# Splitting the last low-half weight subtraction over two engines, with a new order of the output-projection and early modulation matmuls

A Trainium2 kernel in raw Bass, reviewed for correctness before it was run.

## The reference

~~~python
import jax, jax.numpy as jnp
from jax import lax
import numpy as np
D_MODEL = 1024
BATCH = 1
SEQ = 128
DEPTH = 1
DEC_BATCH = 1
DEC_SEQ = 256
PAST_LEN = 128
GRID_W = 64
POOL_WIDTH = 512
POOL_GROUPS = 4
POOL_GROUP_DIM = POOL_WIDTH // POOL_GROUPS
POOL_WINDOWS = (2, 4, 8, 16)
MLSTM_HEADS = 4
MLSTM_HEAD_DIM = 128
MLSTM_WIDTH = MLSTM_HEADS * MLSTM_HEAD_DIM
MIX_WIDTH = POOL_WIDTH + MLSTM_WIDTH
N_DIR = 2
GATE_COLS = N_DIR * 2 * MLSTM_HEADS
IN_COLS = POOL_WIDTH + 4 * MLSTM_WIDTH + GATE_COLS
CHUNK = 64
N_EXPERTS = 64
TOP_K = 6
N_EXPERT_GROUPS = 8
TOPK_GROUPS = 4
EXPERT_DIM = 256
SHARED_DIM = 256
ROUTED_SCALE = 2.5
N_MOD = 6
EPS = 1e-6
kernel_name = "hybrid_pool_mlstm_moe_flow_step"
def rmsnorm(x, g):
    xf = x.astype(jnp.float32)
    y = xf * lax.rsqrt(jnp.mean(xf * xf, axis=-1, keepdims=True) + EPS)
    return y * g.astype(jnp.float32)
def box_mean(x, w, axis):
    n = x.shape[axis]
    xf = x.astype(jnp.float32)
    pad = [(0, 0)] * x.ndim
    pad[axis] = (1, 0)
    cs = jnp.pad(jnp.cumsum(xf, axis=axis), pad)
    idx = jnp.arange(n)
    lo = jnp.clip(idx - w // 2, 0, n)
    hi = jnp.clip(idx + w - w // 2, 0, n)
    s = jnp.take(cs, hi, axis=axis) - jnp.take(cs, lo, axis=axis)
    shape = [1] * x.ndim
    shape[axis] = n
    cnt = (hi - lo).astype(jnp.float32).reshape(shape)
    return s / cnt
def pool_mixer(u, w_pool, pool_scale, grid):
    B, T, _ = u.shape
    ug = u.astype(jnp.float32).reshape(B, T, POOL_GROUPS, POOL_GROUP_DIM)
    diffs = []
    for g, w in enumerate(POOL_WINDOWS):
        xg = ug[:, :, g, :]
        if grid:
            rows = T // GRID_W
            x2 = xg.reshape(B, rows, GRID_W, POOL_GROUP_DIM)
            mean = box_mean(box_mean(x2, w, 1), w, 2).reshape(B, T, POOL_GROUP_DIM)
        else:
            mean = box_mean(xg, w, 1)
        diffs.append(mean - xg)
    d = jnp.stack(diffs, axis=2)
    y = jnp.einsum("btgc,gce->btge", d, w_pool).reshape(B, T, POOL_WIDTH)
    return y * pool_scale
def mlstm_scan(q, k, v, log_i, log_f, C0, n0, m0):
    B, H, T, Dh = q.shape
    nc = T // CHUNK
    def chunks(a):
        return jnp.moveaxis(a.reshape(a.shape[:2] + (nc, CHUNK) + a.shape[3:]), 2, 0)
    causal = jnp.tril(jnp.ones((CHUNK, CHUNK), dtype=bool))
    def step(carry, xs):
        C, n, m = carry
        qc, kc, vc, ai, lf = xs
        b = jnp.cumsum(lf, axis=-1)
        d_intra = jnp.where(causal, b[..., :, None] - b[..., None, :] + ai[..., None, :], -jnp.inf)
        m_inter = b + m[..., None]
        m_t = jnp.maximum(m_inter, jnp.max(d_intra, axis=-1))
        w_inter = jnp.exp(m_inter - m_t)
        p = jnp.exp(d_intra - m_t[..., None]) * jnp.einsum("bhtd,bhsd->bhts", qc, kc)
        num = w_inter[..., None] * jnp.einsum("bhtd,bhde->bhte", qc, C) + jnp.einsum("bhts,bhse->bhte", p, vc)
        den = w_inter * jnp.einsum("bhtd,bhd->bht", qc, n) + jnp.sum(p, axis=-1)
        h = num / jnp.maximum(jnp.abs(den), jnp.exp(-m_t))[..., None]
        b_last = b[..., -1]
        g = b_last[..., None] - b + ai
        m_new = jnp.maximum(b_last + m, jnp.max(g, axis=-1))
        w_c = jnp.exp(b_last + m - m_new)
        kw = jnp.exp(g - m_new[..., None])[..., None] * kc
        C_new = w_c[..., None, None] * C + jnp.einsum("bhsd,bhse->bhde", kw, vc)
        n_new = w_c[..., None] * n + jnp.sum(kw, axis=2)
        return (C_new, n_new, m_new), h
    carry0 = (C0.astype(jnp.float32), n0.astype(jnp.float32), m0.astype(jnp.float32))
    (C, n, m), h = lax.scan(step, carry0, (chunks(q), chunks(k), chunks(v), chunks(log_i), chunks(log_f)))
    h = jnp.moveaxis(h, 0, 2).reshape(B, H, T, Dh)
    return h, C, n, m
def mlstm_mixer(q, k, v, o, gate_pre, b_gate, C0, n0, m0):
    B, T, _ = q.shape
    def heads(a):
        return a.astype(jnp.float32).reshape(B, T, MLSTM_HEADS, MLSTM_HEAD_DIM).transpose(0, 2, 1, 3)
    qh = heads(q)
    kh = heads(k) * (MLSTM_HEAD_DIM ** -0.5)
    vh = heads(v)
    pre = gate_pre.astype(jnp.float32).reshape(B, T, N_DIR, 2, MLSTM_HEADS) + b_gate.astype(jnp.float32)
    pre = pre.transpose(0, 2, 3, 4, 1)
    log_i = pre[:, :, 0]
    log_f = jax.nn.log_sigmoid(pre[:, :, 1])
    h_f, Cf, nf, mf = mlstm_scan(qh, kh, vh, log_i[:, 0], log_f[:, 0], C0[:, 0], n0[:, 0], m0[:, 0])
    rev = lambda a: jnp.flip(a, axis=2)
    h_b, Cb, nb, mb = mlstm_scan(rev(qh), rev(kh), rev(vh), rev(log_i[:, 1]), rev(log_f[:, 1]),
                                 C0[:, 1], n0[:, 1], m0[:, 1])
    h = (h_f + rev(h_b)).transpose(0, 2, 1, 3).reshape(B, T, MLSTM_WIDTH)
    y = jax.nn.sigmoid(o.astype(jnp.float32)) * h
    return y, jnp.stack([Cf, Cb], axis=1), jnp.stack([nf, nb], axis=1), jnp.stack([mf, mb], axis=1)
def moe(h, w_router, b_router, w_expert_gu, w_expert_down, w_shared_gu, w_shared_down):
    T = h.shape[0]
    s = jax.nn.sigmoid(jnp.einsum("td,de->te", h, w_router.astype(jnp.float32)))
    biased = s + b_router.astype(jnp.float32)
    grouped = biased.reshape(T, N_EXPERT_GROUPS, N_EXPERTS // N_EXPERT_GROUPS)
    gscore = jnp.sum(lax.top_k(grouped, 2)[0], axis=-1)
    _, gidx = lax.top_k(gscore, TOPK_GROUPS)
    gmask = jnp.sum(jax.nn.one_hot(gidx, N_EXPERT_GROUPS, dtype=jnp.float32), axis=1)
    emask = jnp.repeat(gmask, N_EXPERTS // N_EXPERT_GROUPS, axis=1)
    masked = jnp.where(emask > 0, biased, -jnp.inf)
    _, eidx = lax.top_k(masked, TOP_K)
    sel = jnp.take_along_axis(s, eidx, axis=-1)
    wts = sel / jnp.sum(sel, axis=-1, keepdims=True) * ROUTED_SCALE
    combine = jnp.sum(jax.nn.one_hot(eidx, N_EXPERTS, dtype=jnp.float32) * wts[..., None], axis=1)
    gu = jnp.einsum("td,edf->tef", h, w_expert_gu)
    act = jax.nn.silu(gu[..., :EXPERT_DIM]) * gu[..., EXPERT_DIM:] * combine[..., None]
    routed = jnp.einsum("tef,efd->td", act, w_expert_down)
    gs = h @ w_shared_gu
    shared = (jax.nn.silu(gs[..., :SHARED_DIM]) * gs[..., SHARED_DIM:]) @ w_shared_down
    return routed + shared
def layer(x, mod, grid, C0, n0, m0, g_pre_mix, w_in, b_gate, w_pool, pool_scale, w_out, g_post_mix,
          g_pre_ffn, w_router, b_router, w_expert_gu, w_expert_down, w_shared_gu, w_shared_down, g_post_ffn):
    B, T, D = x.shape
    shift_a, scale_a, gate_a, shift_f, scale_f, gate_f = [mod[:, i][:, None, :] for i in range(N_MOD)]
    h = rmsnorm(x, g_pre_mix) * (1.0 + scale_a) + shift_a
    z = h @ w_in
    u = z[..., :POOL_WIDTH]
    o0 = POOL_WIDTH
    q = z[..., o0:o0 + MLSTM_WIDTH]
    k = z[..., o0 + MLSTM_WIDTH:o0 + 2 * MLSTM_WIDTH]
    v = z[..., o0 + 2 * MLSTM_WIDTH:o0 + 3 * MLSTM_WIDTH]
    o = z[..., o0 + 3 * MLSTM_WIDTH:o0 + 4 * MLSTM_WIDTH]
    gate_pre = z[..., o0 + 4 * MLSTM_WIDTH:]
    y_pool = pool_mixer(u, w_pool, pool_scale, grid)
    y_ml, C, n, m = mlstm_mixer(q, k, v, o, gate_pre, b_gate, C0, n0, m0)
    mix = jnp.concatenate([y_pool, y_ml], axis=-1) @ w_out
    x = x + gate_a * rmsnorm(mix, g_post_mix)
    h = rmsnorm(x, g_pre_ffn) * (1.0 + scale_f) + shift_f
    f = moe(h.reshape(B * T, D), w_router, b_router, w_expert_gu, w_expert_down,
            w_shared_gu, w_shared_down).reshape(B, T, D)
    x = x + gate_f * rmsnorm(f, g_post_ffn)
    return x, C, n, m
def setup_inputs(seed: int = 0) -> dict:
    key = jax.random.key(seed)
    ks = jax.random.split(key, 26)
    D = D_MODEL
    H, Dh = MLSTM_HEADS, MLSTM_HEAD_DIM
    def nrm(k, shape, s):
        return jax.random.normal(k, shape, jnp.float32) * s
    def gain(k):
        return 1.0 + nrm(k, (DEPTH, D), 0.05)
    b_i = nrm(ks[0], (DEPTH, N_DIR, 1, H), 0.1)
    b_f = 3.0 + 3.0 * jax.random.uniform(ks[1], (DEPTH, N_DIR, 1, H), jnp.float32)
    return {
        "x_prompt": nrm(ks[2], (BATCH, SEQ, D), 1.0),
        "x_sample": nrm(ks[3], (DEC_BATCH, DEC_SEQ, D), 1.0),
        "state_C": nrm(ks[4], (DEC_BATCH, DEPTH, N_DIR, H, Dh, Dh), 0.3),
        "state_n": nrm(ks[5], (DEC_BATCH, DEPTH, N_DIR, H, Dh), 0.3),
        "state_m": nrm(ks[6], (DEC_BATCH, DEPTH, N_DIR, H), 1.0),
        "c": nrm(ks[7], (DEC_BATCH, D), 1.0),
        "c_ctx": nrm(ks[8], (D,), 1.0),
        "w_ada": nrm(ks[9], (DEPTH, D, N_MOD * D), 0.5 * D ** -0.5),
        "b_ada": nrm(ks[10], (DEPTH, N_MOD * D), 0.1),
        "g_pre_mix": gain(ks[11]),
        "w_in": nrm(ks[12], (DEPTH, D, IN_COLS), D ** -0.5),
        "b_gate": jnp.concatenate([b_i, b_f], axis=2),
        "w_pool": nrm(ks[13], (DEPTH, POOL_GROUPS, POOL_GROUP_DIM, POOL_GROUP_DIM), POOL_GROUP_DIM ** -0.5),
        "pool_scale": 1.0 + nrm(ks[14], (DEPTH, POOL_WIDTH), 0.1),
        "w_out": nrm(ks[15], (DEPTH, MIX_WIDTH, D), MIX_WIDTH ** -0.5),
        "g_post_mix": gain(ks[16]),
        "g_pre_ffn": gain(ks[17]),
        "w_router": nrm(ks[18], (DEPTH, D, N_EXPERTS), D ** -0.5),
        "b_router": nrm(ks[19], (DEPTH, N_EXPERTS), 0.01),
        "w_expert_gu": nrm(ks[20], (DEPTH, N_EXPERTS, D, 2 * EXPERT_DIM), D ** -0.5),
        "w_expert_down": nrm(ks[21], (DEPTH, N_EXPERTS, EXPERT_DIM, D), EXPERT_DIM ** -0.5),
        "w_shared_gu": nrm(ks[22], (DEPTH, D, 2 * SHARED_DIM), D ** -0.5),
        "w_shared_down": nrm(ks[23], (DEPTH, SHARED_DIM, D), SHARED_DIM ** -0.5),
        "g_post_ffn": gain(ks[24]),
    }
def reference(x_prompt, x_sample, state_C, state_n, state_m, c, c_ctx, w_ada, b_ada, g_pre_mix, w_in,
              b_gate, w_pool, pool_scale, w_out, g_post_mix, g_pre_ffn, w_router, b_router, w_expert_gu,
              w_expert_down, w_shared_gu, w_shared_down, g_post_ffn):
    B_ctx = x_prompt.shape[0]
    B_lat = x_sample.shape[0]
    xp = x_prompt.astype(jnp.float32)
    xs = x_sample.astype(jnp.float32)
    zC = jnp.zeros((B_ctx, N_DIR, MLSTM_HEADS, MLSTM_HEAD_DIM, MLSTM_HEAD_DIM), jnp.float32)
    zn = jnp.zeros((B_ctx, N_DIR, MLSTM_HEADS, MLSTM_HEAD_DIM), jnp.float32)
    zm = jnp.zeros((B_ctx, N_DIR, MLSTM_HEADS), jnp.float32)
    new_C, new_n, new_m = [], [], []
    for l in range(DEPTH):
        wts = (g_pre_mix[l], w_in[l], b_gate[l], w_pool[l], pool_scale[l], w_out[l], g_post_mix[l],
               g_pre_ffn[l], w_router[l], b_router[l], w_expert_gu[l], w_expert_down[l],
               w_shared_gu[l], w_shared_down[l], g_post_ffn[l])
        mod_ctx = (jax.nn.silu(c_ctx.astype(jnp.float32)) @ w_ada[l] + b_ada[l]).reshape(1, N_MOD, D_MODEL)
        mod_lat = (jax.nn.silu(c.astype(jnp.float32)) @ w_ada[l] + b_ada[l]).reshape(B_lat, N_MOD, D_MODEL)
        xp, Cc, nc_, mc = layer(xp, mod_ctx, False, zC, zn, zm, *wts)
        new_C.append(Cc)
        new_n.append(nc_)
        new_m.append(mc)
        xs, _, _, _ = layer(xs, mod_lat, True, state_C[:, l], state_n[:, l], state_m[:, l], *wts)
    new_state_C = jnp.stack(new_C, axis=1)
    new_state_n = jnp.stack(new_n, axis=1)
    new_state_m = jnp.stack(new_m, axis=1)
    return (xp, xs, new_state_C, new_state_n, new_state_m)
_drawn_inputs = setup_inputs
def setup_inputs(seed=0):
    import zlib
    import numpy as np
    out = dict(_drawn_inputs(seed))
    spreads = {}
    factors = {'g_post_ffn': 4.048}
    for name, (base, spread) in spreads.items():
        noise = np.random.default_rng([zlib.crc32(name.encode()), seed]).standard_normal(out[name].shape)
        drawn = base * np.exp(spread * noise) if base else spread * noise
        out[name] = __import__('jax').numpy.asarray(drawn.astype(out[name].dtype))
    for name, factor in factors.items():
        out[name] = (out[name] * factor).astype(out[name].dtype)
    return out
~~~

## The kernel before

This version passed the check below.

Parts that the change does not touch are left out, as marked.

~~~python
from contextlib import ExitStack
import numpy as np
import concourse.bass as bass
from concourse import mybir
P = 128
D = 1024
NC = D // P
T_CTX, T_LAT = 128, 256
T = T_CTX + T_LAT
NT = T // P
GRID_W = 64
WINDOWS = (2, 4, 8, 16)
H = 4
DH = 128
DV = DH + 1
MW = H * DH
NE = 64
NG = 8
TOPK = 6
TOPG = 4
F = 256
CAP = 64
EPS = 1e-6
ROUTED_SCALE = 2.5
NEG = -1e30
BIG = 1e30
FAR = 4096.0
BLOCK = 32
SLOTS = 5
PSLOTS = 4
RING = 8
BATCH = 4
FIXED = 6
TRIPLES = 3
SINGLES = 23
FIRST_SINGLE = NE - SINGLES
ROUNDS = -(-(T - BLOCK) // CAP)
N_OVER = (T * TOPK) // (BLOCK + 1) + 1
N_OVER += -N_OVER % 4
N_TAB = NE + N_OVER + 2
OVER_PAIRS = N_OVER // 2
LIFT = float(1 << 20)
# ... lines 43 to 73 left out
PLAN = plan()
GROUPS = len(PLAN)
LOADS = [r for g in PLAN for r, _, _ in g]
BATCHES = [[0, 1, 2]] + [list(range(k, min(k + BATCH, GROUPS))) for k in range(3, GROUPS, BATCH)]
NB = len(BATCHES)
BATCH_OF = [(b, j) for b, groups in enumerate(BATCHES) for j in range(len(groups))]
ENDS = [groups[-1] + 1 for groups in BATCHES]
# ... lines 81 to 84 left out
ALU = mybir.AluOpType
ACT = mybir.ActivationFunctionType
AX = mybir.AxisListType
C_IDENT = 0
C_TRI = C_IDENT + P
C_ONES = C_TRI + P
C_MASK = C_ONES + P
C_IOTA = C_MASK + 2 * P
C_RANK = C_IOTA + P
C_INDEX = C_RANK + 1
C_ROUND = C_INDEX + 1
C_KEY = C_ROUND + ROUNDS
C_END = C_KEY + NE
# ... lines 98 to 124 left out
class Chain:
    def __init__(self, engine, semaphore, count=0):
        self.engine, self.semaphore, self.count = engine, semaphore, count
    def add(self, instruction):
        instruction.then_inc(self.semaphore, 1)
        self.count = self.count + 1
    def wait(self):
        self.engine.wait_ge(self.semaphore, self.count)
    def link(self, instruction):
        self.add(instruction)
        self.wait()
def build_layer(nc, t_in, t_out):
    with ExitStack() as ctx:
# ... lines 138 to 150 left out
        def sem(name):
            return ctx.enter_context(nc.semaphore(name))
# ... lines 153 to 195 left out
        BC = region(24576)
        Z = region(49152)
# ... lines 198 to 261 left out
        R = BC
# ... lines 263 to 288 left out
        psum = ctx.enter_context(nc.psum_tensor("psum", [P, 8 * 512], F32))
# ... lines 290 to 309 left out
        gT_done, gT_ready, em_ready, ktok_done, ktok_ready = (
            sem("gT_done"), sem("gT_ready"), sem("em_ready"), sem("ktok_done"), sem("ktok_ready"))
        w_hi_ready, w_lo_ready, half_used = sem("w_hi_ready"), sem("w_lo_ready"), sem("half_used")
        th_ready, tl_ready, mhi_ready = sem("th_ready"), sem("tl_ready"), sem("mhi_ready")
        dT_done, dT_ready, yp_done, yp_ready = sem("dT_done"), sem("dT_ready"), sem("yp_done"), sem("yp_ready")
# ... lines 315 to 317 left out
        pv_done, nd_ready, unit_ready, kw_ready, c_ready = (
            sem("pv_done"), sem("nd_ready"), sem("unit_ready"), sem("kw_ready"), sem("c_ready"))
        yml_ready, mT_done, mT_ready, mods_out, mods_final = (
            sem("yml_ready"), sem("mT_done"), sem("mT_ready"), sem("mods_out"), sem("mods_final"))
        bc_in = [sem("bc_ctx_in"), sem("bc_lat_in")]
        wo_done, msq, tn_ready, x1_ready, xsq, hp_ready, hi_ready, lo_ready = (
# ... lines 324 to 342 left out
        mod_dram = nc.dram_tensor("mod_rows", [2, 12, 512], F32).ap()
        x_dram = nc.dram_tensor("x_mid", [P, NT, D], F32).ap()
        def rows_to_dram(engine, m, first, end, semaphore):
            engine.dma_start(mod_dram[m, first:end, :].rearrange("i (j x) -> j i x", j=4), modrow[m:m + 97:32, first:end, :])\
                .then_inc(semaphore, 16)
        def row_from_dram(engine, dst, m, first, semaphore):
            engine.dma_start(dst, mod_dram[m:m + 1, first:first + 2, :].rearrange("m i x -> m (i x)").broadcast_to([P, D]))\
                .then_inc(semaphore, 16)
        w_ada = t_in["w_ada"][0].rearrange("(p c) n -> p c n", c=NC)
# ... lines 352 to 357 left out
        COL = {"u": 0, "q": MW, "k": 2 * MW, "v": 3 * MW, "o": 4 * MW}
        order = ["a0", "a2", "q", "a1", "a3", "a4", "a5", "k", "v", "a6", "a7", "o", "u", "a8", "a9",
                 "w0", "w1", "a10", "a11", "s"]
        chunk = {name: i for i, name in enumerate(order)}
        PRE = len(order) // PSLOTS
        assert len(order) % PSLOTS == 0 and chunk["s"] % PSLOTS == PSLOTS - 1
        def pre(s):
            return PRE if s < PSLOTS else 0
        def loads_of(s):
            return len(range(s, NE, SLOTS))
# ... lines 368 to 378 left out
        def dn_base(s):
            return 1 if s == PSLOTS - 1 else 0
        z_units = ([("q", i) for i in range(H)] + [("k", i) for i in range(H)] + [("v", i) for i in range(NT)]
                   + [("o", i) for i in range(NT)] + [("u", i) for i in range(NT)])
        by_act = [n for n, (w, _) in enumerate(z_units) if w in "qkou"]
        by_dve = [n for n, (w, _) in enumerate(z_units) if w == "v"]
        ends = {n: w for n, (w, _) in enumerate(z_units) if n + 1 == len(z_units) or z_units[n + 1][0] != w}
        def wait_chunk(engine, name):
            engine.wait_ge(gu_used[chunk[name] % PSLOTS], chunk[name] // PSLOTS + 1)
        def wait_unit(engine, n):
            if n in ends:
                wait_chunk(engine, ends[n])
            else:
                engine.wait_ge(z_done, n + 1 - sum(m < n for m in ends))
        def z_bank(n):
            w, i = z_units[n]
            return (1, 2, 0, 7)[i] if w == "q" else 2 + i
        def before(n):
            same = [m for m in range(n) if z_bank(m) == z_bank(n)]
            return same[-1] if same else None
        SPLIT = [(w, half) for w in ("q", "k", "v", "o", "u", "w0", "w1") for half in range(2)]
        PARTS = ((0, 2), (2, 4), (4, 6), (6, 8))
        ON_ACT = (3, 7)
        def half_free(engine, k):
            if k >= 2:
                w, half = SPLIT[k - 2]
                if half == 0:
                    engine.wait_ge(half_used, k // 2)
                else:
                    wait_chunk(engine, w)
        def low(engine, k):
            w, half = SPLIT[k]
            s = chunk[w] % PSLOTS
            cs = slice(4 * half, 4 * half + 4)
            engine.wait_ge(w_hi_ready, k + 1)
            engine.tensor_tensor(w_lo[s][:, cs, :], w_gu[s][:, cs, :], w_hi[half][:, :, :].bitcast(F32), ALU.subtract)\
                .then_inc(w_lo_ready, 1)
        def three(t, out, lhs, rhs, start, stop):
            t.matmul(out, lhs[0], rhs[0], start=start, stop=False)
            t.matmul(out, lhs[0], rhs[1], start=False, stop=False)
            return t.matmul(out, lhs[1], rhs[0], start=False, stop=stop)
        SH_BANK = [0, 2, 4]
        STEPS = 9
        def natural(d, tile):
            if d == 0:
                return slice(P * tile, P * tile + P)
            first = T_CTX - 1 if tile == 0 else T - 1 - P * (tile - 1)
            last = first - P
            return slice(first, last if last >= 0 else None, -1)
        def blocks(d):
            return [(0, 0), (1, 1), (1, 2) if d == 0 else (2, 1), (2, 2)]
        def products(t, n):
            h, d = divmod(n, 2)
            row = H * d + h
            if n >= 1:
                t.wait_ge(c_ready, n)
            for i in range(1, NT):
                ins = t.matmul(bank(7, DV * (i - 1), DV * i), qT[:, h, P * i:P * i + P], c0n[:, row, :],
                               start=True, stop=True)
            t.wait_ge(kw_ready, n + 1)
            t.matmul(bank(7, 2 * DV, 3 * DV), kw[n % 2][:, :], v1[:, 0, h, :], start=True, stop=True).then_inc(state_done, 1)
            t.wait_ge(p_ready, n + 1)
            if n >= 1:
                t.wait_ge(pv_read, 2 * n)
            pt = p_t[n % 2]
# ... lines 444 to 453 left out
        HALF = (slice(0, NC // 2), slice(NC // 2, NC))
        HALVED_FIRST, HALVED_LAST = 2 * SLOTS, NE - len(PLAN[-1]) - len(PLAN[-2])
# ... lines 456 to 463 left out
        OVER_STEP = BATCHES[NB - 2][0]
# ... lines 465 to 476 left out
        def columns_of(b, c):
            first = unit[b][c, 0]
            steps = [unit[b][c, g] - first for g in (1, 2)]
            assert all(unit[b][c, g] == first + sum(d for n, d in enumerate(steps) if g >> n & 1)
                       for g in range(len(BATCHES[b])))
            if len(BATCHES[b]) == 3:
                return hgT[:, :, :].rearrange("p (g c) q -> p c g q", c=NC)[:, c, 0:3, :], False
            at_bit = [slice(None) if 1 << (4 - n) in steps else first >> (4 - n) & 1 for n in range(5)]
            return bits[:, at_bit[0], at_bit[1], at_bit[2], at_bit[3], at_bit[4], :], steps == sorted(steps)
        def found_after(k):
# ... lines 487 to 490 left out
        def _(sp):
# ... lines 492 to 494 left out
            def constants_of_mixer():
# ... lines 496 to 503 left out
                sp.dma_start(b_router[:, :], t_in["b_router"][0:1, :].broadcast_to([P, NE])).then_inc(router_in, 16)
            issued = ["a0", "a2", "q", "a1", "a3", "q", "a4", "k", "v", "a5", "a6", "o", "a7"] + order[chunk["u"]:]
            for turn, name in enumerate(issued):
                i = chunk[name]
                s = i % PSLOTS
                if i >= PSLOTS:
                    sp.wait_ge(gu_used[s], i // PSLOTS)
                if name == "q" and "q" in issued[turn + 1:]:
                    sp.dma_start(w_gu[s][:, 0:NC // 2, :], chunk_source(name)[:, 0:NC // 2, :]).then_inc(q_in, 16)
                    continue
                if name == "q":
                    sp.dma_start(w_gu[s][:, NC // 2:NC, :], chunk_source(name)[:, NC // 2:NC, :]).then_inc(gu_in[s], 16)
                    continue
                sp.dma_start(w_gu[s][:, :, :], chunk_source(name)).then_inc(gu_in[s], 16)
                if name == "a6":
                    constants_of_mixer()
                if name == "s":
                    wait_chunk(sp, "w1")
                    sp.dma_start(w_dn[s][:, :, :], w_sdn).then_inc(dn_in[s], 16)
            for e in (0, 1, 2, 4, 3):
                if e < PSLOTS:
                    sp.wait_ge(gu_used[e], PRE)
                else:
# ... lines 527 to 531 left out
                for h in HALF:
                    sp.dma_start(w_gu[e][:, h, :], w_egu[e, :, h, :]).then_inc(gu_half(e, h), 16)
                if not dn_base(e):
                    sp.dma_start(w_dn[e][:, :, :], w_edn[e]).then_inc(dn_in[e], 16)
# ... lines 536 to 598 left out
        def _(a):
# ... lines 600 to 612 left out
            def high(k):
# ... lines 614 to 617 left out
                else:
                    a.wait_ge(gu_in[i % PSLOTS], 16 * (i // PSLOTS + 1))
                half_free(a, k)
                a.activation(w_hi[half][:, :, :], w_gu[i % PSLOTS][:, 4 * half:4 * half + 4, :], ACT.Copy)\
                    .then_inc(w_hi_ready, 1)
            high(0)
            def shifted(c):
                for m, (lo, hi) in enumerate(((0, T_CTX), (T_CTX, T))):
                    a.activation(hT[:, c, lo:hi], psum[:, T * c + lo:T * c + hi], ACT.Identity,
                                 bias=modT[:, 0, c, m:m + 1], scale=modT[:, 1, c, m:m + 1]).then_inc(h1_act, 1)
            def high_tokens(first, end):
                here = [c for c in range(end) if c in ON_ACT]
                a.wait_ge(h1_dve, 2 * (end - len(here)))
                if here:
                    a.wait_ge(h1_act, 2 * len(here))
# ... lines 633 to 743 left out
            def norm_mix(i):
                if i < NT - 1:
                    a.wait_ge(wo_done, i + 1)
                else:
                    wait_chunk(a, "w1")
                own.link(a.activation(junk[:, :], bank(2 * i, 0, 1024), ACT.Square, accum_out=sum_sq[:, i:i + 1]))
                a.activation(sum_sq[:, i:i + 1], sum_sq[:, i:i + 1], ACT.Sqrt, bias=eps, scale=1.0 / D)\
# ... lines 751 to 867 left out
        def _(v):
# ... lines 869 to 911 left out
            def shifted(c):
                if c + 1 in ON_ACT:
                    v.wait_ge(h1_act, 2 * ON_ACT.index(c + 1) + 2)
                for m, (lo, hi) in enumerate(((0, T_CTX), (T_CTX, T))):
                    v.tensor_scalar(hT[:, c, lo:hi], psum[:, T * c + lo:T * c + hi], modT[:, 1, c, m:m + 1],
# ... lines 917 to 929 left out
            def ada_sums(i, c_first=0, c_end=NC):
# ... lines 931 to 933 left out
                if c_first == 0:
                    v.wait_ge(gu_in[s], 16 * (n // PSLOTS + 1))
                    if i >= 6:
                        wait_chunk(v, f"a{i - 1}")
# ... lines 938 to 981 left out
            SEG = ((0, T_CTX), (T_CTX, T))
            for lo, hi in SEG:
                own.add(v.tensor_tensor_scan(g_b[:, lo:hi], g_lf[:, lo:hi], g_lf[:, lo:hi], 0.0, ALU.add, ALU.bypass))
            own.wait()
            own.link(v.tensor_tensor(g_u[:, :], g_in[:, :], g_b[:, :], ALU.subtract))
            for (lo, hi), init in zip(SEG, (0.0, m0)):
                own.add(v.tensor_tensor_scan(g_mx[:, lo:hi], g_u[:, lo:hi], g_u[:, lo:hi], init, ALU.max, ALU.max))
# ... lines 989 to 1053 left out
            def probabilities(n):
# ... lines 1055 to 1060 left out
                cut = 3 if d == 0 else 2
                rest = bank(sb, P * (cut - 2), 2 * P)
                own.add(v.tensor_tensor(p_t[n % 2][:, 0:cut, :], e_t[n % 2][:, 0:cut, :],
                                        bank(sa, 0, P * cut).rearrange("p (b t) -> p b t", b=cut), ALU.mult))
                v.tensor_tensor(p_t[n % 2][:, cut:4, :], e_t[n % 2][:, cut:4, :],
                                rest.rearrange("p (b t) -> p b t", b=4 - cut), ALU.mult).then_inc(p_ready, 1)
            masked_maxima(0)
            masked_maxima(1)
# ... lines 1069 to 1078 left out
            for i in range(NT):
                v.wait_ge(mhi_ready, i + 1)
                v.tensor_tensor(tT_lo[:, 4:8, P * i:P * i + P], bank(6 + i % 2).rearrange("p (h t) -> p h t", h=H),
                                tT_hi[1][:, :, P * i:P * i + P].bitcast(F32), ALU.subtract).then_inc(mT_ready, 1)
            def bcast(k, i):
                return bc[:, k + 3 * (i > 0), :]
            def mix_normed(i):
                v.wait_ge(msq, i + 1)
                own.link(v.reciprocal(rstd[:, i:i + 1], sum_sq[:, i:i + 1]))
                v.wait_ge(bc_in[min(i, 1)], 48)
                if i:
                    v.wait_ge(x1_ready, i)
                v.scalar_tensor_tensor(tn[:, :], bank(2 * i, 0, 1024), rstd[:, i:i + 1], bcast(0, i), ALU.mult, ALU.mult)\
                    .then_inc(tn_ready, 1)
            def modulated(i):
                v.wait_ge(xsq, i + 1)
                own.link(v.reciprocal(rstd2[:, i:i + 1], sum_sq2[:, i:i + 1]))
                if i:
                    v.wait_ge(h2T_done, 2 * i)
                    v.wait_ge(hi_ready, i)
                    v.wait_ge(lo_ready, i)
                own.link(v.scalar_tensor_tensor(hp[:, :], x[:, i, :], rstd2[:, i:i + 1], bcast(1, i), ALU.mult, ALU.mult))
                v.tensor_tensor(hp[:, :], hp[:, :], bcast(2, i), ALU.add).then_inc(hp_ready, 1)
            def residual(i):
                v.wait_ge(tn_ready, i + 1)
                v.tensor_tensor(x[:, i, :], x[:, i, :], tn[:, :], ALU.add).then_inc(x1_ready, 1)
            def low_part(i):
                v.wait_ge(hi_ready, i + 1)
                v.tensor_tensor(h_lo[:, i, :, :], hp[:, :].rearrange("p (q c) -> p c q", c=NC),
                                h_hi[:, i, :, :].bitcast(F32), ALU.subtract)\
                    .then_inc(lo_ready, 1)
            mix_normed(0)
            residual(0)
            mix_normed(1)
            modulated(0)
            residual(1)
            mix_normed(2)
            low_part(0)
            modulated(1)
            ada_evac(10)
            residual(2)
            ada_evac(11)
            low_part(1)
            modulated(2)
            low_part(2)
            def sh_a(i):
                v.wait_ge(silu_ready, i + 1)
                if i:
                    v.wait_ge(aT_done, i)
                v.tensor_tensor(act_s[:, :, :].rearrange("s j q -> s q j"), sil_s[:, :].rearrange("s (q j) -> s q j", j=2),
                                bank(SH_BANK[i], F, 2 * F).rearrange("s (q j) -> s q j", j=2), ALU.mult)\
                    .then_inc(a_ready, 1)
            sh_a(0)
            v.wait_ge(prob_ready, 1)
            v.wait_ge(router_in, 32)
            own.link(v.tensor_tensor(biased[:, :, :], s_prob[:, :, :], b_router[:, :].unsqueeze(1).broadcast_to([P, NT, NE]),
                                     ALU.add))
            for i in range(NT):
                for g in range(NG):
# ... lines 1138 to 1172 left out
            def f_first(i):
                for n in range(2):
                    if (i, n) != (NT - 1, 1):
                        v.wait_ge(f_done, 2 * i + n + 1)
                    else:
                        v.wait_ge(dn_used[PSLOTS - 1], 1)
                    v.tensor_copy(f_acc[:, i, 512 * n:512 * (n + 1)], bank(5 + n)).then_inc(f_added, 1)
            sh_a(1)
# ... lines 1181 to 1189 left out
            own.link(v.tensor_copy(comb2[:, :, :, 0], comb[:, :, :]))
            own.link(v.tensor_tensor(comb2[:, :, :, 1], comb[:, :, :], comb2[:, :, :, 0].bitcast(F32), ALU.subtract))
            v.wait_ge(pos_done, 1)
            ranks = bank(3, 0, NT * NE).rearrange("p (i e) -> p i e", i=NT)
# ... lines 1194 to 1199 left out
            v.tensor_scalar(beaten[:, :], key[0:NE, :], items[0:NE, 0:1], None, ALU.is_lt).then_inc(beaten_ready, 1)
            def slots_of(e, weights, rows, column, first, width, after=None):
                own.add(v.tensor_copy(weights[:, :, 2 + 2 * column:4 + 2 * column],
                                      comb2[:, :, bass.ds(e, 1), :].rearrange("p i o w -> p i (o w)")))
                for i in range(NT):
                    dst = rows[:, i, first:first + width]
                    if after is None:
                        ins = v.tensor_scalar(dst, iota[:, 0:width], posm[:, i, bass.ds(e, 1)], None, ALU.is_equal)
# ... lines 1208 to 1212 left out
            def make_onehot(b, j):
                k = BATCHES[b][j]
                if j == 0 and b >= 2:
                    v.wait_ge(hgT_done, NC * (b - 1))
                    v.wait_ge(slots_done, ENDS[b - 2])
                for column, (r, first, n) in enumerate(PLAN[k]):
                    e = r if r < FIXED else v.value_load(table_e[0:1, r:r + 1], min_val=0, max_val=NE - 1)
                    ins = slots_of(e, token_w[:, b % 2, j, :, :], onehot[b % 2][:, :, P * j:P * j + P], column,
                                   BLOCK * first, BLOCK * n)
                    if (j, column) == (len(BATCHES[b]) - 1, len(PLAN[k]) - 1):
                        ins.then_inc(oh_ready, 1)
# ... lines 1224 to 1249 left out
            HALVES = [(0, CAP), (CAP, P)]
# ... lines 1251 to 1302 left out
            def low_y(p):
                v.wait_ge(yhi_ready, p + 1)
                v.tensor_tensor(y_lo[:, :], bank(3, 0, 1024), y_hi[:, :].bitcast(F32), ALU.subtract).then_inc(y_ready, 1)
            def f_add(p):
                for c in range(6):
# ... lines 1308 to 1317 left out
            def over_count():
                own.link(v.tensor_scalar(match[0:1, 0, 0:OVER_PAIRS], const[0:1, C_IOTA:C_IOTA + OVER_PAIRS], 2.0,
                                         index[0:1, ROUNDS - 1, NE - 1:NE], ALU.mult, ALU.is_lt))
                own.link(v.tensor_reduce(items[0:1, 2:3], match[0:1, 0, 0:OVER_PAIRS], AX.X, ALU.add))
                by_parity = match[0:1, 0, 0:OVER_PAIRS].rearrange("p (n two) -> p two n", two=2)
                own.link(v.tensor_reduce(items[0:1, 3:5], by_parity, AX.X, ALU.add))
                own.link(v.tensor_tensor(items[0:1, 3:4], items[0:1, 3:4], items[0:1, 4:5], ALU.subtract))
                own.link(v.tensor_copy(table_e[0:1, N_TAB + 1:N_TAB + 2], items[0:1, 3:4]))
                v.tensor_copy(table_e[0:1, N_TAB:N_TAB + 1], items[0:1, 2:3]).then_inc(tab_ready, 1)
# ... lines 1327 to 1395 left out
        def _(g):
            g.wait_ge(zeroed, 2)
            ada_rows = t_in["b_ada"][0].rearrange("(i j x) -> j i x", i=12, j=4)
            for m in range(2):
                g.dma_start(modrow[m:m + 97:32, :, :], ada_rows).then_inc(rows_in, 16)
                for n, name in enumerate(("g_pre_mix", "g_post_mix", "g_pre_ffn")):
                    g.dma_start(grow[m:m + 97:32, n, :, :], t_in[name][0].rearrange("(i j x) -> j i x", i=2, j=4))\
                        .then_inc(rows_in, 16)
            low(g, 0)
            g.wait_ge(gu_in[3], 16)
            g.dma_start(wgs[:, :, :], w_in[:, :, 5 * MW:5 * MW + 16]).then_inc(gate_in, 16)
            with nc.allow_non_contiguous_dma(reason="a few single gate and state values"):
                for d in range(2):
                    g.dma_start(b_gate[32 * d:32 * d + H, :], t_in["b_gate"][0, d].rearrange("g h -> h g"))\
                        .then_inc(gate_in, 16)
                    g.dma_start(m0[32 * d:32 * d + H, :], t_in["state_m"][0, 0, d].rearrange("(h o) -> h o", o=1))\
                        .then_inc(gate_in, 16)
            for k in range(1, 12):
                low(g, k)
            g.wait_ge(th_ready, len(PARTS) + 1)
            g.tensor_tensor(tT_lo[:, 0:4, :], hT[:, 0:4, :], tT_hi[0][:, :, :].bitcast(F32), ALU.subtract).then_inc(tl_ready, 1)
            g.wait_ge(mods_out, 32)
            g.wait_ge(m_out, 32)
            g.wait_ge(unit_ready, 2 * H)
            for m in range(2):
                for k, first in enumerate((4, 8, 6)):
                    row_from_dram(g, bc[:, 3 * m + k, :], m, first, bc_in[m])
            low(g, 12)
            low(g, 13)
            g.wait_ge(mods_final, 2)
            g.wait_ge(x1_ready, NT)
            g.dma_start(x_dram, x[:, :, :]).then_inc(x_saved, 16)
            g.wait_ge(grow2_ready, 1)
            for i in range(NT):
                g.tensor_scalar(token_w[:, :, :, i, 0:2].rearrange("p b j w -> p (b j) w"),
                                const[:, C_INDEX:C_INDEX + 1].unsqueeze(1).broadcast_to([P, 2 * BATCH, 2]),
                                float(P * i), None, ALU.add).then_inc(ident_ready, 1)
            for i in range(NT):
                g.tensor_scalar(iota3[:, i, :], iota, float(P * i), None, ALU.add).then_inc(iota_ready, 1)
            for m in range(2):
                rows_to_dram(g, m, 10, 12, gate_out)
            g.wait_ge(a_ready, NT + GROUPS)
            g.wait_ge(gate_out, 32)
            for m in range(2):
                row_from_dram(g, gate_rows[m][:, :], m, 10, gate_rows_in)
        @block.tensor
        def _(t):
            def ada(i):
                n = chunk[f"a{i}"]
                s = n % PSLOTS
                if i == 0:
                    t.wait_ge(sc_ready, 1)
                t.wait_ge(gu_in[s], 16 * (n // PSLOTS + 1))
                b = 6 + i % 2
                if i >= 4:
                    t.wait_ge(mod_ready, max(i - 1, 4))
                    t.wait_ge(z_act, min(i - 1, 4))
                for c in range(NC):
                    for j in range(4):
                        ins = t.matmul(bank(b, P * (i % 4), P * (i % 4) + P)[32 * j:32 * j + 32, :],
                                       scT[:, c, :], w_gu[s][:, c, P * j:P * j + P],
                                       start=(c == 0), stop=(c == NC - 1), tile_position=(0, 32 * j))
                ins.then_inc(gu_used[s], 1)
            def ada_total(i):
# ... lines 1460 to 1470 left out
                ins.then_inc(ada_summed, 1)
            ada(0)
            t.wait_ge(const_in, 16)
            for i in range(NT):
                t.wait_ge(xn_ready, i + 1)
                for c in range(NC):
                    ins = t.transpose(psum[:, T * c + P * i:T * c + P * i + P], xn[:, i, P * c:P * c + P], ident)
            ada(2)
            def modulation_T(half):
                t.wait_ge(mod_a_ready, half + 1)
                if half:
                    t.wait_ge(modT_ready, half)
                for i in (half, 2 + half):
                    ins = t.matmul(bank(6, P + 8 * i, P + 8 * i + 8), modrow[:, i, :],
                                   ident.rearrange("p (j r) -> p j r", j=4)[:, :, 0:2], start=True, stop=True)
                ins.then_inc(modT_done, 1)
            modulation_T(0)
            ada(1)
            def z_chunk(w):
                units = [n for n, (name, _) in enumerate(z_units) if name == w]
                s = chunk[w] % PSLOTS
                for half in range(2):
                    t.wait_ge(w_lo_ready, SPLIT.index((w, half)) + 1)
                    if w == "q":
                        t.wait_ge(tl_ready, 2 * half + 1)
                    for n in units:
                        i = z_units[n][1]
                        if (w, half, i) == ("q", 0, 2):
                            ada(3)
                        if (w, half, i) == ("q", 0, 3):
                            modulation_T(1)
                        prior = before(n)
                        if half == 0 and prior is not None:
                            if prior in by_act:
                                t.wait_ge(z_act, by_act.index(prior) + 1)
                            else:
                                t.wait_ge(z_dve, by_dve.index(prior) + 1)
                        for j in range(4):
                            c = 4 * half + j
                            if n == 0 and j == 2:
                                t.wait_ge(tl_ready, 2 * half + 2)
                            if w in "qk":
                                cols = slice(DH * i, DH * (i + 1))
                                ins = three(t, bank(z_bank(n), 0, T), (w_hi[half][:, j, cols], w_lo[s][:, c, cols]),
                                            (tT_hi[half][:, j, :], tT_lo[:, c, :]), c == 0, c == NC - 1)
                            else:
                                cols = slice(P * i, P * (i + 1))
                                ins = three(t, bank(z_bank(n)), (tT_hi[half][:, j, cols], tT_lo[:, c, cols]),
                                            (w_hi[half][:, j, :], w_lo[s][:, c, :]), c == 0, c == NC - 1)
                        if half:
                            ins.then_inc(gu_used[s] if n in ends else z_done, 1)
                    if half == 0:
                        ins.then_inc(half_used, 1)
            for w in "qkvou":
                if w == "k":
                    wait_chunk(t, "a4")
                z_chunk(w)
# ... lines 1528 to 1605 left out
            for n in range(2 * H):
# ... lines 1607 to 1609 left out
                if n % 2 and n // 2 + 2 < H:
                    scores(n // 2 + 2)
            def wo_step(n, half, i):
                s = chunk[f"w{n}"] % PSLOTS
                for j in range(4):
                    c = 4 * half + j
                    cols = slice(P * i, P * (i + 1))
                    ins = three(t, bank(2 * i + n), (tT_hi[half][:, j, cols], tT_lo[:, c, cols]),
                                (w_hi[half][:, j, :], w_lo[s][:, c, :]), c == 0, c == NC - 1)
                if half == 0 and i == NT - 1:
                    ins.then_inc(half_used, 1)
                elif half == 1 and i == NT - 1:
                    ins.then_inc(gu_used[s], 1)
                elif half == 1 and n == 1:
                    ins.then_inc(wo_done, 1)
            t.wait_ge(w_lo_ready, SPLIT.index(("w0", 0)) + 1)
            t.wait_ge(tl_ready, len(PARTS) + 1)
            t.wait_ge(p_ready, 2 * H)
            def mixed_T(i):
                t.wait_ge(yml_ready, i + 1)
                if i == 0:
                    t.wait_ge(unit_ready, 2 * H)
                    t.wait_ge(c_ready, 2 * H)
                if i == 2:
                    t.wait_ge(mT_ready, 1)
                for h in range(H):
                    ins = t.transpose(bank(6 + i % 2, P * h, P * h + P), hsum[:, i, DH * h:DH * (h + 1)], ident)
                ins.then_inc(mT_done, 1)
            wo_step(0, 0, 0)
            wo_step(0, 0, 1)
            mixed_T(0)
            mixed_T(1)
            wo_step(0, 0, 2)
            mixed_T(2)
            rest = [(0, 1), (1, 0), (1, 1)]
            for step in range(3 * NT):
                (n, half), i = rest[step // NT], step % NT
                if step < NT:
                    t.wait_ge(mT_ready, i + 1)
                if i == 0:
                    t.wait_ge(w_lo_ready, SPLIT.index((f"w{n}", half)) + 1)
                wo_step(n, half, i)
            s_sh = PSLOTS - 1
            def tokens_T(i):
                t.wait_ge(hp_ready, i + 1)
                for c in range(NC):
                    ins = t.transpose(bank(2 * i, P * c, P * c + P), hp[:, c::NC], ident)
                    if c % 4 == 3:
                        ins.then_inc(h2T_done, 1)
            def sh_gu(i, between=None):
                t.wait_ge(gu_in[s_sh], 16 * PRE)
                for c in range(NC):
                    if c % 4 == 0:
                        t.wait_ge(h2T_ready, 2 * i + c // 4 + 1)
                    if c == 4 and between is not None:
                        tokens_T(between)
                    ins = t.matmul(bank(SH_BANK[i]), hT[:, c, P * i:P * i + P], w_gu[s_sh][:, c, :],
                                   start=(c == 0), stop=(c == NC - 1))
                ins.then_inc(sh_gu_done if i < NT - 1 else gu_used[s_sh], 1)
            def transposes(count, src):
                t.wait_ge(a_ready, count)
                for j in range(2):
                    ins = t.transpose(bank(7, P * j, P * j + P), src[:, j, :], ident)
                ins.then_inc(aT_done, 1)
            EVERY = [(i, part) for i in range(NT) for part in (h_hi, h_lo)]
            def gather(b, c, products=range(2 * NT)):
                width = P * len(BATCHES[b])
                if products[0] == 0 and NC * b + c >= 2:
                    t.wait_ge(hgT_ready, NC * b + c - 1)
# ... lines 1679 to 1684 left out
            def sh_down(i):
                t.wait_ge(actT_ready, i + 1)
                t.wait_ge(dn_in[s_sh], 16)
                for n in range(2):
# ... lines 1689 to 1693 left out
                    ins.then_inc(f_done if (i, n) != (NT - 1, 1) else dn_used[s_sh], 1)
            t.wait_ge(mT_ready, NT)
            ada(10)
            tokens_T(0)
            ada(11)
            sh_gu(0, 1)
            sh_gu(1, 2)
# ... lines 1701 to 1735 left out
            def slots(rows, weights, j, owners):
                end = 2 + 2 * owners
                for i in range(NT):
                    ins = t.matmul(bank(7, 16 * j, 16 * j + end), rows[:, i, :], weights[:, i, 0:end],
                                   start=(i == 0), stop=(i == NT - 1))
                ins.then_inc(slots_done, 1)
# ... lines 1742 to 1751 left out
            def tiles_of(group_slots, width):
                made = []
                for s, first, end in group_slots:
                    for col in range(first, end, width):
                        made.append((s, slice(col, col + width), col + width == end))
                return made
            def over_rows():
# ... lines 1759 to 1761 left out
            def gate_up(tiles, column, uses, in_halves):
                for c in range(NC):
# ... lines 1764 to 1768 left out
                    for s, rows, last in tiles:
                        ins = t.matmul(bank(2)[rows, :], column(c)[:, rows], w_gu[s][:, c, :],
                                       start=(c == 0), stop=(c == NC - 1), tile_position=(0, rows.start))
                        if c in (NC // 2 - 1, NC - 1) and last:
# ... lines 1773 to 1897 left out
_INS = ["x_prompt", "x_sample", "state_C", "state_n", "state_m", "c", "c_ctx", "w_ada", "b_ada", "g_pre_mix", "w_in",
        "b_gate", "w_pool", "pool_scale", "w_out", "g_post_mix", "g_pre_ffn", "w_router", "b_router", "w_expert_gu",
        "w_expert_down", "w_shared_gu", "w_shared_down", "g_post_ffn"]
_OUTS = [(1, T_CTX, D), (1, T_LAT, D), (1, 1, 2, H, DH, DH), (1, 1, 2, H, DH), (1, 1, 2, H)]
def kernel(**inputs):
# ... lines 1903 to 1910 left out
    for key, a in arrays.items():
        t_in[key[3:]] = nc.dram_tensor(key, a.shape, mybir.dt.from_np(a.dtype), kind="ExternalInput").ap()
    t_out = [nc.dram_tensor(f"out_{i}", shape, F32, kind="ExternalOutput").ap() for i, shape in enumerate(_OUTS)]
# ... lines 1914 to 1917 left out
~~~

## The change

The change shortens the path around the output projection. The low part of the second half of chunk `w1` is cut in two, so that GpSimd computes rows 4 to 5 and VectorE rows 6 to 7 at the same time. The tensor engine then interleaves the `w1` steps so that token tile 0 finishes before tile 2's first half, which lets the post-mix norm start sooner. In the `q` chunk, `ada(3)` and `modulation_T(1)` are each issued one unit earlier, so that the second half of the modulation is ready sooner.

~~~diff
--- before.py
+++ after.py
@@ -412,8 +412,15 @@
             cs = slice(4 * half, 4 * half + 4)
             engine.wait_ge(w_hi_ready, k + 1)
             engine.tensor_tensor(w_lo[s][:, cs, :], w_gu[s][:, cs, :], w_hi[half][:, :, :].bitcast(F32), ALU.subtract)\
                 .then_inc(w_lo_ready, 1)
+        LAST_HALF = SPLIT.index(("w1", 1))
+        LAST_CUT = 6
+        def last_low(engine, first, end):
+            s = chunk["w1"] % PSLOTS
+            engine.wait_ge(w_hi_ready, LAST_HALF + 1)
+            engine.tensor_tensor(w_lo[s][:, first:end, :], w_gu[s][:, first:end, :],
+                                 w_hi[1][:, first - 4:end - 4, :].bitcast(F32), ALU.subtract).then_inc(w_lo_ready, 1)
         def three(t, out, lhs, rhs, start, stop):
             t.matmul(out, lhs[0], rhs[0], start=start, stop=False)
             t.matmul(out, lhs[0], rhs[1], start=False, stop=False)
             return t.matmul(out, lhs[1], rhs[0], start=False, stop=stop)
@@ -1106,8 +1113,9 @@
                 v.wait_ge(hi_ready, i + 1)
                 v.tensor_tensor(h_lo[:, i, :, :], hp[:, :].rearrange("p (q c) -> p c q", c=NC),
                                 h_hi[:, i, :, :].bitcast(F32), ALU.subtract)\
                     .then_inc(lo_ready, 1)
+            last_low(v, LAST_CUT, NC)
             mix_normed(0)
             residual(0)
             mix_normed(1)
             modulated(0)
@@ -1420,9 +1428,9 @@
             for m in range(2):
                 for k, first in enumerate((4, 8, 6)):
                     row_from_dram(g, bc[:, 3 * m + k, :], m, first, bc_in[m])
             low(g, 12)
-            low(g, 13)
+            last_low(g, 4, LAST_CUT)
             g.wait_ge(mods_final, 2)
             g.wait_ge(x1_ready, NT)
             g.dma_start(x_dram, x[:, :, :]).then_inc(x_saved, 16)
             g.wait_ge(grow2_ready, 1)
@@ -1494,11 +1502,11 @@
                     if w == "q":
                         t.wait_ge(tl_ready, 2 * half + 1)
                     for n in units:
                         i = z_units[n][1]
+                        if (w, half, i) == ("q", 0, 1):
+                            ada(3)
                         if (w, half, i) == ("q", 0, 2):
-                            ada(3)
-                        if (w, half, i) == ("q", 0, 3):
                             modulation_T(1)
                         prior = before(n)
                         if half == 0 and prior is not None:
                             if prior in by_act:
@@ -1640,16 +1648,20 @@
             mixed_T(0)
             mixed_T(1)
             wo_step(0, 0, 2)
             mixed_T(2)
-            rest = [(0, 1), (1, 0), (1, 1)]
-            for step in range(3 * NT):
-                (n, half), i = rest[step // NT], step % NT
-                if step < NT:
-                    t.wait_ge(mT_ready, i + 1)
-                if i == 0:
-                    t.wait_ge(w_lo_ready, SPLIT.index((f"w{n}", half)) + 1)
-                wo_step(n, half, i)
+            t.wait_ge(w_lo_ready, SPLIT.index(("w0", 1)) + 1)
+            for i in range(NT):
+                t.wait_ge(mT_ready, i + 1)
+                wo_step(0, 1, i)
+            t.wait_ge(w_lo_ready, SPLIT.index(("w1", 0)) + 1)
+            wo_step(1, 0, 0)
+            wo_step(1, 0, 1)
+            t.wait_ge(w_lo_ready, LAST_HALF + 2)
+            wo_step(1, 1, 0)
+            wo_step(1, 0, 2)
+            wo_step(1, 1, 1)
+            wo_step(1, 1, 2)
             s_sh = PSLOTS - 1
             def tokens_T(i):
                 t.wait_ge(hp_ready, i + 1)
                 for c in range(NC):
~~~

## The check

The check is the build for the chip, then a run in the instruction-level simulator with its race detector on. The run must end, and the outputs must be finite and agree with the reference within bounds. The ways it can end:

A. it passes
B. a data race: two accesses to the same memory (SBUF, PSUM or DRAM) that nothing orders, a PSUM bank conflict among them
C. a semaphore race: a wait that different increments can meet, or an increment or clear that is not ordered with a wait and can change what the wait sees
D. deadlock or hang: instructions wait on each other for ever, whether the build finds the cycle, the simulator stops, or the run times out
E. NaN or inf turns up in an output or on the way
F. wrong values: finite, but they differ from the reference by more than the check allows
G. a read of memory that was never written or still holds another tile's data, or an access out of bounds
H. the build refuses the kernel: no space, an operand or instruction that the hardware rules do not allow, or a check of the builder such as low-precision accumulation
I. the chip stops the program with an error

## The review, before the run

**`w_lo_ready`, the riskiest object.** Before, only GpSimd raised it, once per `low(g, k)`. A wait for k+1 therefore meant that halves 0 to k were done. Now GpSimd raises it 13 times through `low(g, 0)` to `low(g, 12)`, and once in `last_low(g, 4, LAST_CUT)`. VectorE raises it once in `last_low(v, LAST_CUT, NC)`. The total is 15, so `t.wait_ge(w_lo_ready, LAST_HALF + 2)` (13 + 2) needs every increment and is sound.

The intermediate wait `t.wait_ge(w_lo_ready, SPLIT.index(("w1", 0)) + 1)` is for 13. It is meant to show that `low(g, 12)` has written `w_lo[0][:, 0:4, :]`. The question is whether VectorE's increment can arrive before that one.
- VectorE waits for `w_hi_ready` 14, which is ACT's `high(13)`.
- `high(13)` goes through `half_free(a, 13)`. `SPLIT[11]` is `("w0", 1)`, so it waits for `wait_chunk(a, "w0")`.
- That is raised by `wo_step(0, 1, 2)`, which needs `w_lo_ready` 12 only.
- `low(g, 12)` needs `w_hi_ready` 13 and sits behind six `row_from_dram` issues on GpSimd.

No visible line orders `low(g, 12)` before VectorE's `last_low`. Twelve GpSimd increments plus VectorE's one also make 13. The tensor engine could then run `wo_step(1, 0, 0)` on an unwritten low half. In likely timing GpSimd is done first, because three `wo_step` calls and `high(13)` lie in between, so values may come out right. The wait can still be met by different increments, which a race detector should report. The code elsewhere keeps such streams apart, with `h1_act` and `h1_dve`, `z_act` and `z_dve`, and one `bc_in` per row set.

The wait for 12 is safe: VectorE's increment comes after `wo_step(0, 1, 2)`, which comes after that wait.

**The split itself.** VectorE covers rows 6:8 with `w_hi[1][:, 2:4]`, and GpSimd covers 4:6 with `w_hi[1][:, 0:2]`. The ranges are disjoint and complete, and the dtypes match `low`. Reload of `w_gu[0]` waits for `gu_used[0]` at 5, raised by `wo_step(1, 1, 2)` after the wait for 15. Safe.

**Deadlock.** VectorE now blocks on `high(13)` before `mix_normed(0)`. That call already needed `msq`, which needs `wo_done` 1, which needs `high(13)`. No cycle appears.

**Order of the `wo` steps.** Each bank `2*i + n` still sees half 0 before half 1, so `start` and `stop` are right. `wo_done` rises after (1,1,0) and (1,1,1), when banks 0/1 and 2/3 are complete. `gu_used[0]` rises on (1,1,2), the last step. The seventh `half_used` comes later, but `half_free` waits for at most 6. `wo_step(1, 0, 2)` now follows the first `wo_done` and still reads `w_hi[0]` and `tT_hi[0]`. If `junk` or `tn` shared those bytes, that would be a data race. The allocations are not shown, so a little doubt stays.

**`ada(3)` and `modulation_T(1)`.** In half 0 of `q` no unit signals anything before the last unit's `half_used`, and after unit 0 no unit waits. Moving each call one unit earlier meets the same semaphore facts as before. `ada(3)` writes columns 384 to 511 of bank 7. `q` unit 3 in bank 7 still comes after `modulation_T(1)` has waited for `mod_a_ready` 2. `a3` is loaded after `ada(0)` frees slot 0, before the second half of `q`. No new hang or bank conflict is found.

**Numerics and build.** The products and the accumulation order within each bank are unchanged. Both inputs are SBUF fp32 views, which GpSimd and VectorE may use.

**Least trusted place:** the wait for 13 on `w_lo_ready`, now fed by two engines.

Chances: A 12%, B 8%, C 74%, D 2%, E 0.5%, F 1.5%, G 1%, H 0.5%, I 0.5%.

Forecast: C

## The result

The version failed with a semaphore race.

~~~text
SemaphoreRace: DVE (I-3071) increments semaphore 168:w_lo_ready from 13 to 14 and is not ordered after PE (I-7827)'s wait for it >= 13, which can be met by Pool (I-6828) (incremented it to 13) and also by this update: on hardware the wait may pass after either.
~~~

## The repair

A later version passed the same check. Against the failing version:

~~~diff
--- before.py
+++ after.py
@@ -303,18 +303,19 @@
         zeroed, sc_ready, sq_ready, xn_ready = sem("zeroed"), sem("sc_ready"), sem("sq_ready"), sem("xn_ready")
         mod_ready, modT_done, modT_ready = sem("mod_ready"), sem("modT_done"), sem("modT_ready")
         mod_a_ready, h1_act, h1_dve = sem("mod_a_ready"), sem("h1_act"), sem("h1_dve")
         wgp_ready, gates_done, z_done, z_act, z_dve = (
             sem("wgp_ready"), sem("gates_done"), sem("z_done"), sem("z_act"), sem("z_dve"))
         abs_ready, soft_ready, scans_ready, w_ready, nat_ready = (
             sem("abs_ready"), sem("soft_ready"), sem("scans_ready"), sem("w_ready"), sem("nat_ready"))
         gT_done, gT_ready, em_ready, ktok_done, ktok_ready = (
             sem("gT_done"), sem("gT_ready"), sem("em_ready"), sem("ktok_done"), sem("ktok_ready"))
+        w_lo_last = sem("w_lo_last")
         w_hi_ready, w_lo_ready, half_used = sem("w_hi_ready"), sem("w_lo_ready"), sem("half_used")
         th_ready, tl_ready, mhi_ready = sem("th_ready"), sem("tl_ready"), sem("mhi_ready")
         dT_done, dT_ready, yp_done, yp_ready = sem("dT_done"), sem("dT_ready"), sem("yp_done"), sem("yp_ready")
         st_done, nm_done, masked, e_ready, p_ready = (
             sem("st_done"), sem("nm_done"), sem("masked"), sem("e_ready"), sem("p_ready"))
         pv_read, state_done = sem("pv_read"), sem("state_done")
         pv_done, nd_ready, unit_ready, kw_ready, c_ready = (
             sem("pv_done"), sem("nd_ready"), sem("unit_ready"), sem("kw_ready"), sem("c_ready"))
         yml_ready, mT_done, mT_ready, mods_out, mods_final = (
@@ -409,23 +410,23 @@
         def low(engine, k):
             w, half = SPLIT[k]
             s = chunk[w] % PSLOTS
             cs = slice(4 * half, 4 * half + 4)
             engine.wait_ge(w_hi_ready, k + 1)
             engine.tensor_tensor(w_lo[s][:, cs, :], w_gu[s][:, cs, :], w_hi[half][:, :, :].bitcast(F32), ALU.subtract)\
                 .then_inc(w_lo_ready, 1)
         LAST_HALF = SPLIT.index(("w1", 1))
         LAST_CUT = 6
-        def last_low(engine, first, end):
+        def last_low(engine, first, end, semaphore):
             s = chunk["w1"] % PSLOTS
             engine.wait_ge(w_hi_ready, LAST_HALF + 1)
             engine.tensor_tensor(w_lo[s][:, first:end, :], w_gu[s][:, first:end, :],
-                                 w_hi[1][:, first - 4:end - 4, :].bitcast(F32), ALU.subtract).then_inc(w_lo_ready, 1)
+                                 w_hi[1][:, first - 4:end - 4, :].bitcast(F32), ALU.subtract).then_inc(semaphore, 1)
         def three(t, out, lhs, rhs, start, stop):
             t.matmul(out, lhs[0], rhs[0], start=start, stop=False)
             t.matmul(out, lhs[0], rhs[1], start=False, stop=False)
             return t.matmul(out, lhs[1], rhs[0], start=False, stop=stop)
         SH_BANK = [0, 2, 4]
         STEPS = 9
         def natural(d, tile):
             if d == 0:
                 return slice(P * tile, P * tile + P)
@@ -1108,19 +1109,19 @@
                 v.tensor_tensor(hp[:, :], hp[:, :], bcast(2, i), ALU.add).then_inc(hp_ready, 1)
             def residual(i):
                 v.wait_ge(tn_ready, i + 1)
                 v.tensor_tensor(x[:, i, :], x[:, i, :], tn[:, :], ALU.add).then_inc(x1_ready, 1)
             def low_part(i):
                 v.wait_ge(hi_ready, i + 1)
                 v.tensor_tensor(h_lo[:, i, :, :], hp[:, :].rearrange("p (q c) -> p c q", c=NC),
                                 h_hi[:, i, :, :].bitcast(F32), ALU.subtract)\
                     .then_inc(lo_ready, 1)
-            last_low(v, LAST_CUT, NC)
+            last_low(v, LAST_CUT, NC, w_lo_last)
             mix_normed(0)
             residual(0)
             mix_normed(1)
             modulated(0)
             residual(1)
             mix_normed(2)
             low_part(0)
             modulated(1)
             ada_evac(10)
@@ -1423,19 +1424,19 @@
             g.wait_ge(th_ready, len(PARTS) + 1)
             g.tensor_tensor(tT_lo[:, 0:4, :], hT[:, 0:4, :], tT_hi[0][:, :, :].bitcast(F32), ALU.subtract).then_inc(tl_ready, 1)
             g.wait_ge(mods_out, 32)
             g.wait_ge(m_out, 32)
             g.wait_ge(unit_ready, 2 * H)
             for m in range(2):
                 for k, first in enumerate((4, 8, 6)):
                     row_from_dram(g, bc[:, 3 * m + k, :], m, first, bc_in[m])
             low(g, 12)
-            last_low(g, 4, LAST_CUT)
+            last_low(g, 4, LAST_CUT, w_lo_ready)
             g.wait_ge(mods_final, 2)
             g.wait_ge(x1_ready, NT)
             g.dma_start(x_dram, x[:, :, :]).then_inc(x_saved, 16)
             g.wait_ge(grow2_ready, 1)
             for i in range(NT):
                 g.tensor_scalar(token_w[:, :, :, i, 0:2].rearrange("p b j w -> p (b j) w"),
                                 const[:, C_INDEX:C_INDEX + 1].unsqueeze(1).broadcast_to([P, 2 * BATCH, 2]),
                                 float(P * i), None, ALU.add).then_inc(ident_ready, 1)
             for i in range(NT):
@@ -1650,19 +1651,20 @@
             wo_step(0, 0, 2)
             mixed_T(2)
             t.wait_ge(w_lo_ready, SPLIT.index(("w0", 1)) + 1)
             for i in range(NT):
                 t.wait_ge(mT_ready, i + 1)
                 wo_step(0, 1, i)
             t.wait_ge(w_lo_ready, SPLIT.index(("w1", 0)) + 1)
             wo_step(1, 0, 0)
             wo_step(1, 0, 1)
-            t.wait_ge(w_lo_ready, LAST_HALF + 2)
+            t.wait_ge(w_lo_ready, LAST_HALF + 1)
+            t.wait_ge(w_lo_last, 1)
             wo_step(1, 1, 0)
             wo_step(1, 0, 2)
             wo_step(1, 1, 1)
             wo_step(1, 1, 2)
             s_sh = PSLOTS - 1
             def tokens_T(i):
                 t.wait_ge(hp_ready, i + 1)
                 for c in range(NC):
                     ins = t.transpose(bank(2 * i, P * c, P * c + P), hp[:, c::NC], ident)
~~~

## Which parts matter

Each of these was run through the same check:

- only the part of the repair at lines 312 to 312 (from `w_hi_ready, w_lo_ready, half_used = sem("w_hi_ready"), sem("w_lo_ready`) of the failing version: failed with a semaphore race, as before
- the repair without its part at lines 422 to 422 (from `w_hi[1][:, first - 4:end - 4, :].bitcast(F32), ALU.subtract).then_inc(`) of the failing version: failed with a semaphore race, as before
- the repair without its part at lines 1659 to 1659 (from `t.wait_ge(w_lo_ready, LAST_HALF + 2)`) of the failing version: deadlocked ("DeadlockException: Deadlock detected! / simulate(): machine quiescent with 53 timeline(s) still parked — deadlock: /   core 0 I-2044: parked on DeviceAcquire { device: Engine { engine: Activation, component: WAIT_STAGE }, role: OTHER, parts: DeviceParts { mask: 65535, mode: 0 } }")

## Why

**The fault.** `w_lo_ready` went from one producer to two, while an intermediate wait on it still assumed one. GpSimd raises it in `low(g, 0)` to `low(g, 12)`, which is 13 times, and once more in `last_low(g, 4, LAST_CUT)`. VectorE raises it once in `last_low(v, LAST_CUT, NC)`.

The tensor engine waits for 13 in `t.wait_ge(w_lo_ready, SPLIT.index(("w1", 0)) + 1)`. `SPLIT.index(("w1", 0))` is 12, so the wait is meant to say that `low(g, 12)` has written rows 0:4 of `w_lo` for `w1`. Thirteen GpSimd increments meet it. Twelve from GpSimd and one from VectorE meet it too.

**Why nothing forbids the second way.** VectorE's `last_low` waits for `w_hi_ready` 14, that is, for ACT's `high(13)`. Through `half_free(a, 13)` that waits for chunk `w0`, which `wo_step(0, 1, 2)` releases. In the tensor engine's code that step stands before the wait for 13. VectorE may therefore increment before that wait has passed.

`low(g, 12)` itself waits only for `w_hi_ready` 13 and runs on GpSimd's own stream, behind that stream's earlier waits. No line shown orders it before VectorE's increment.

The message says this. In the simulated run Pool took the count to 13 and DVE then took it to 14. The DVE update is not ordered after the wait for 13, so on hardware either could have met it.

The other waits are sound. VectorE's increment follows `wo_step(0, 1, 2)`, and so the waits up to 12. The wait for 15, `LAST_HALF + 2`, needs every increment.

**The repair.** VectorE gets its own semaphore, `w_lo_last`, passed into `last_low`. `w_lo_ready` is then raised by GpSimd alone, 14 times, so 13 again means that `low(g, 12)` is done. The tensor engine's join becomes `LAST_HALF + 1`, which is 14, plus `t.wait_ge(w_lo_last, 1)`. This cures the ordering and does not merely silence the check, because the wait for 13 can no longer be met by the wrong producer.

**What the part runs show.**
- The declaration alone left the race.
- The repair without the changed `then_inc` line left the race, because both engines still raised `w_lo_ready`.
- The repair without the changed join deadlocked. The tensor engine's wait for 15 stands before `wo_step(1, 1, 0)`. In the code shown, the increments of `w_lo_ready` are then GpSimd's 14, the last of them in `last_low`, so nothing supplies the fifteenth. The message names an ACT instruction parked on acquiring ACT's wait stage. That would fit one held up behind a `norm_mix` that waits for `wo_done`, but the message does not say so.

So the redirected increment and the corrected join are both needed. The signature and the two call sites only carry the semaphore.

**What has nothing to do with it.** The row ranges 4:6 and 6:8 as such, the new order of the `wo_step` calls and the earlier `ada(3)` and `modulation_T(1)` all stay in the version that passed.

**Not settled.** The evidence does not show how close in time the two increments come. It also does not show whether outputs would ever have been wrong, because the only result shown is the race report.

## On a chip

Yes in principle: if VectorE finished before `low(g, 12)`, `wo_step(1, 0, 0)` could multiply by whatever `w_lo` slot 0 still held in rows 0:4. By the chunk indices, and if the allocations left out do not share that space, that is the low part of chunk `u`, so the projection could be silently wrong. This rests on the code and on the tool's words that "on hardware the wait may pass after either"; how often it would happen is not shown, and in the simulated run Pool came first.

## The review in hindsight

The review was right, and its first section decided it. It listed every increment of `w_lo_ready` per engine and then asked of the waits for 12, 13 and 15 whether a different set of increments could meet them: "Twelve GpSimd increments plus VectorE's one also make 13." It backed this by following VectorE's start through `high(13)` to `wo_step(0, 1, 2)`, which shows VectorE free to run before the wait. By the same chain it cleared the wait for 12, and by the total it cleared the wait for 15.

One phrase is loose. It speaks of "an unwritten low half", but slot 0 of `w_lo` had served chunk `u` (index 12) before `w1` (index 16). The bytes would be stale and finite rather than never written, provided the allocations, which are left out, do not share that space with anything else.

## What to carry to other kernels

When one producer's work is split over two engines, look at every wait on its semaphore, not only the final one. A count that needs all increments stays sound, but an intermediate count may stop naming a particular producer, so check whether the new increment is ordered after that wait. Give the second engine its own semaphore, and correct the joining count in the same edit: here, leaving the old total behind turned the race into a deadlock.
